# A change to a kernel

A Trainium2 kernel in Tile. Each change is traced through the code before it is run; then its result is given, and at the end why.

## The inputs

From the reference program:

~~~python
D_MODEL = 1024
BATCH = 1
SEQ = 1024
DEPTH = 2
GRID_W = 64
CTX_LEN = 256
N_EVEN = (DEPTH + 1) // 2
N_ODD = DEPTH // 2
D_FF = -(-8 * D_MODEL // (3 * 256)) * 256
RMS_EPS = 1e-6
FOURIER_CH = D_MODEL // 2
FOURIER_GROUPS = 4
FOURIER_GDIM = FOURIER_CH // FOURIER_GROUPS
HY_CH = D_MODEL - FOURIER_CH
HY_ORDER = 2
HY_SHORT = 3
HY_BANDS = 16
HY_EMB = 1 + 2 * HY_BANDS
HY_FILTER_HID = 64
HY_FAST_DECAY = 0.3
HY_SLOW_DECAY = 1.5
HY_DECAY_TARGET = 1e-2
AB_IN = FOURIER_CH + (HY_ORDER + 1) * HY_CH
NA_HEADS = 16
NA_HEAD_DIM = D_MODEL // NA_HEADS
NA_KH_MAX = 8
NA_KW = 16
NA_QCOLS = NA_KW
NA_KCOLS = 2 * NA_KW
kernel_name = "hybrid_fnet_hyena_natten_dit"
_drawn_inputs = setup_inputs
def setup_inputs(seed: int = 0) -> dict:
    key = jax.random.key(seed)
    ks = jax.random.split(key, 26)
    D = D_MODEL
    def nrm(k, shape, s):
        return jax.random.normal(k, shape, jnp.float32) * s
    return {
        "x": nrm(ks[0], (BATCH, SEQ, D), 1.0),
        "c": nrm(ks[1], (BATCH, D), 1.0),
        "ctx": nrm(ks[2], (BATCH, CTX_LEN, D), 1.0),
        "c_ctx": nrm(ks[3], (D,), 1.0),
        "ada_w": nrm(ks[4], (DEPTH, D, 6 * D), 0.5 * D ** -0.5),
        "ada_b": nrm(ks[5], (DEPTH, 6 * D), 0.02),
        "norm1_g": 1.0 + nrm(ks[6], (DEPTH, D), 0.02),
        "norm2_g": 1.0 + nrm(ks[7], (DEPTH, D), 0.02),
        "ffn_w_gate": nrm(ks[8], (DEPTH, D, D_FF), D ** -0.5),
        "ffn_w_up": nrm(ks[9], (DEPTH, D, D_FF), D ** -0.5),
        "ffn_w_down": nrm(ks[10], (DEPTH, D_FF, D), D_FF ** -0.5),
        "ab_w_in": nrm(ks[11], (N_EVEN, D, AB_IN), D ** -0.5),
        "ab_w_out": nrm(ks[12], (N_EVEN, FOURIER_CH + HY_CH, D), D ** -0.5),
        "hy_conv_w": nrm(ks[13], (N_EVEN, HY_SHORT, (HY_ORDER + 1) * HY_CH), HY_SHORT ** -0.5),
        "hy_conv_b": nrm(ks[14], (N_EVEN, (HY_ORDER + 1) * HY_CH), 0.02),
        "hy_f_w1": nrm(ks[15], (N_EVEN, HY_EMB, HY_FILTER_HID), HY_EMB ** -0.5),
        "hy_f_b1": nrm(ks[16], (N_EVEN, HY_FILTER_HID), 0.02),
        "hy_f_freq": 1.0 + nrm(ks[17], (N_EVEN, HY_FILTER_HID), 0.02),
        "hy_f_w2": nrm(ks[18], (N_EVEN, HY_FILTER_HID, HY_FILTER_HID), HY_FILTER_HID ** -0.5),
        "hy_f_b2": nrm(ks[19], (N_EVEN, HY_FILTER_HID), 0.02),
        "hy_f_w3": nrm(ks[20], (N_EVEN, HY_FILTER_HID, 2 * HY_ORDER * HY_CH), HY_FILTER_HID ** -0.5),
        "hy_bias": nrm(ks[21], (N_EVEN, HY_ORDER, HY_CH), 0.5),
        "na_w_qkv": nrm(ks[22], (N_ODD, D, 3 * D), D ** -0.5),
        "na_w_out": nrm(ks[23], (N_ODD, D, D), D ** -0.5),
        "na_rpb": nrm(ks[24], (N_ODD, NA_HEADS, 2 * NA_KH_MAX - 1, 2 * NA_KW - 1), 0.1),
        "final_g": 1.0 + nrm(ks[25], (D,), 0.02),
    }
def setup_inputs(seed=0):
    import zlib
    import numpy as np
    out = dict(_drawn_inputs(seed))
    spreads = {}
    factors = {'norm1_g': 8.0,
     'norm2_g': 6.653,
     'hy_conv_b': 8.0,
     'hy_f_w1': 3.333,
     'hy_f_b1': 8.0,
     'hy_f_freq': 8.0,
     'hy_f_w2': 2.947,
     'hy_f_b2': 8.0,
     'hy_f_w3': 3.165,
     'na_rpb': 8.0,
     'final_g': 2.813}
    for name, (base, spread) in spreads.items():
        noise = np.random.default_rng([zlib.crc32(name.encode()), seed]).standard_normal(out[name].shape)
        drawn = base * np.exp(spread * noise) if base else spread * noise
        out[name] = __import__('jax').numpy.asarray(drawn.astype(out[name].dtype))
    for name, factor in factors.items():
        out[name] = (out[name] * factor).astype(out[name].dtype)
    return out
~~~

## The kernel

This version passes the check below. Parts that the changes do not touch are left out, as marked.

~~~python
import math
from contextlib import ExitStack, nullcontext
import numpy as np
import concourse.bass as bass
import concourse.tile as tile
from concourse import mybir
from concourse.masks import make_identity
F32 = mybir.dt.float32
F32R = mybir.dt.float32r
F16 = mybir.dt.float16
BF16 = mybir.dt.bfloat16
AF = mybir.ActivationFunctionType
# ... lines 13 to 15 left out
P = 128
D = 1024
KB = D // P
# ... lines 19 to 50 left out
def hyena_consts(L):
    f = np.float32
    H = L // 2
    nb = H // P
# ... lines 55 to 75 left out
    kes = ke.copy()
# ... lines 77 to 99 left out
    nb = H // P
# ... lines 101 to 116 left out
    _, c, s, _ = fourier_consts(LAT)
# ... lines 118 to 122 left out
    _, c, s, _ = fourier_consts(CTX)
# ... lines 124 to 162 left out
class Builder:
# ... lines 164 to 192 left out
    def G(self, dt=F32, w=512):
        return self.pg.tile([P, w], dt, tag="g", name=self.nm("g"))
# ... lines 195 to 203 left out
        return self.PQ() if self.pk >= 6 else self.pp.tile([P, 512], F32, tag="ps", name=self.nm("ps"))
    def PP(self):
        return self.pp.tile([P, 512], F32, tag="ps", name=self.nm("ps"))
# ... lines 207 to 216 left out
    def ldr(self, out, in_):
        self.last_ldr = self.nc.gpsimd.dma_start(out, in_).ins
    def tap(self, name, ap):
        if self.taps is not None and name in self.taps:
# ... lines 221 to 223 left out
    def mm(self, o, l, r, st, sp):
        self.nc.tensor.matmul(o, l, r, start=st, stop=sp)
    def split(self, src, hi, lo, pool=False):
        nc = self.nc
        self.last_hi = nc.scalar.copy(hi, src).ins
# ... lines 229 to 236 left out
    def pair3(self):
        self.p3 = (getattr(self, "p3", 0) + 1) % 3
        tags = ("ws", "ws") if self.p3 == 0 else ("wh", "wl")
        return [self.shifted(g, n) for g, n in zip(tags, ("wh", "wl"))]
    def weights(self, src, w=1024, cut=False, keep=None, wide=False, load=None):
        st = self.S4() if wide else self.pw.tile([P, 1024], F32, tag="ws", name=self.nm("ws"))
# ... lines 243 to 249 left out
    def mat(self, w, dt=F32R):
        self.mk ^= 1
        return self.pw.tile([P, w], dt, tag=("wh", "wl")[self.mk], name=self.nm("mat"))
    def cmat(self, w, src, view=None, small=False, shift=False):
        if small:
            st, m = self.S2(F16), self.S2(F32R, w)
            self.ld(view(st[:, :w]) if view else st[:, :w], src)
            self.nc.scalar.copy(m, st[:, :w])
            return m
        st = self.pw.tile([P, w], F16, tag="ws", name=self.nm("cs"))
        self.ld(view(st) if view else st, src)
        if shift:
            self.mk ^= 1
            m = self.shifted(("wh", "wl")[self.mk], "mat", w)
        else:
            m = self.mat(w)
        self.nc.scalar.copy(m, st)
        return m
    def lin(self, wh, wl, off, ks, x, pcs, view=lambda x: x):
        acc = {pc: self.PS() for pc in pcs}
        n = len(ks)
        for i, kb in enumerate(ks):
            sl = slice(off + i * P, off + (i + 1) * P)
            for w, part in ((wh, 0), (wh, 1), (wl, 0)):
                for pc in pcs:
                    self.mm(acc[pc][:, :WID[pc]], w[:, sl], view(x.ap(part, kb, pc)),
                            i == 0 and w is wh and part == 0, i == n - 1 and w is wl)
        return acc
    def new_act(self, pcs=PCS, wide=True, blocks=range(KB)):
        act = Act()
        for pc in (0, 1):
            for b in blocks if pc in pcs else ():
                if wide:
                    t = self.S4(F32R)
                    act.put(0, b, pc, t[:, :512])
                    act.put(1, b, pc, t[:, 512:])
                else:
                    act.put(0, b, pc, self.S2(F32R))
                    act.put(1, b, pc, self.S2(F32R))
        if 2 in pcs:
            bl = list(blocks)
            for i in range(0, len(bl), 2):
                for part in (0, 1):
                    t = self.S2(F32R)
                    for j in range(2):
                        act.put(part, bl[i + j], 2, t[:, j * 256:(j + 1) * 256])
        return act
    def new_half(self, act, keys):
        w = WID[keys[0][1]]
        t = self.S4(F16, 2048) if w == 512 else self.S2(F16, 1024)
        for k in range(4):
            b, pc = keys[k // 2]
            act.put(k % 2, b, pc, t[:, k * w:(k + 1) * w])
    def weights16(self, src, scale, w=1024, cut=False, load=None):
        st = self.pw.tile([P, 1024], F32, tag="ws", name=self.nm("ws"))
        hi, lo = (self.pw.tile([P, 1024], F16, tag=g, name=self.nm(g)) for g in ("wh", "wl"))
        (load or self.ld)(st.rearrange("p (n k) -> p n k", n=4) if cut else st[:, :w], src)
        self.half_split(st[:, :w], scale, hi[:, :w], lo[:, :w])
        return hi, lo
    def setup(self):
        nc, a = self.nc, self.a
        self.ident = self.C(P)
        make_identity(nc, self.ident)
        self.ones = self.C(P)
        nc.vector.memset(self.ones, 1.0)
        self.wcol = self.C(132)
        self.sums_of = self.C(72)
        self.eps = self.C(1)
        nc.vector.memset(self.eps, EPS)
        self.mask = self.C(4)
        self.ld(self.mask, a["mask"])
        self.gs = self.C(40)
        self.ld(self.gs, a["gs"])
    def ada_begin(self):
        nc, a = self.nc, self.a
        self.ada = {(l, c): self.C(48) for l in (0, 1) for c in (0, 1)}
        self.adab = self.C(96)
        self.ld(self.adab, a["ada_b"])
    def ada_first(self):
        nc, a = self.nc, self.a
        cond = self.C(16)
# ... lines 331 to 351 stand in the diff
                nc.vector.tensor_tensor(t[:, sl], col[:, 0:16].rearrange("p (n c) -> p c n", c=2)[:, c],
                                        self.adab[:, sl], ADD)
                if m == 1:
                    nc.vector.scalar_tensor_tensor(t[:, sl], t[:, sl], 1.0, self.gs[:, 0:8], op0=ADD, op1=MUL)
    def load_cond(self, conds=(0, 1), wide=True):
        self.cond, self.condw = [], []
        for nme in [("c", "c_ctx")[i] for i in conds]:
            t = self.S4() if wide else None
            self.condw.append(t)
            t = [t[:, :512], t[:, 512:]] if wide else [self.S2(), self.S2()]
            for j, x in enumerate(t):
                self.ld(x, self.a[nme][:, j * 512:(j + 1) * 512].partition_broadcast(P))
                self.nc.scalar.activation(x, x, AF.Silu)
            self.cond.append(t)
    def ada_group(self, l, m, conds, where):
        nc, a = self.nc, self.a
        for nb in range(m * 8, m * 8 + 8):
            if where == "s2":
                st = [self.S2(), self.S2()]
                for j in (0, 1):
                    self.ld(st[j], a["ada_w"][l, nb, :, j * 512:(j + 1) * 512])
            else:
                t = self.mat(1024, F32) if where == "mat" else self.S4()
                (self.ldr if where == "s4" else self.ld)(t, a["ada_w"][l, nb])
                st = [t[:, :512], t[:, 512:]]
            for c in reversed(conds):
                col = self.ada[(l, c)][:, nb:nb + 1]
                if where != "s2":
                    o = t if c == 0 else self.T(BF16, 1024)
                    nc.vector.tensor_tensor_reduce(o, t, self.condw[c], 1.0, 0.0, MUL, ADD, col)
                    continue
                half = self.pt.tile([P, 2], F32, tag="ah", name=self.nm("ah"))
                for j in (0, 1):
                    o = st[j] if c == 0 else self.T()
                    nc.vector.tensor_tensor_reduce(o, st[j], self.cond[c][j], 1.0, 0.0, MUL, ADD,
                                                   half[:, j:j + 1])
                nc.vector.tensor_tensor(col, half[:, 0:1], half[:, 1:2], ADD)
            yield
        sl = slice(m * 8, m * 8 + 8)
        for c in conds:
            t = self.ada[(l, c)]
            nc.vector.tensor_tensor(t[:, sl], t[:, sl], self.adab[:, l * 48 + m * 8:l * 48 + m * 8 + 8], ADD)
            if m in (1, 4):
                g = (0 if m == 1 else 2) + l
                nc.vector.scalar_tensor_tensor(t[:, sl], t[:, sl], 1.0, self.gs[:, g * 8:g * 8 + 8], op0=ADD, op1=MUL)
    def ada_col(self, l, pc, m, b):
        return self.ada[(l, 1 if pc == 2 else 0)][:, m * 8 + b:m * 8 + b + 1]
    def square(self, x, b, pc):
        nc = self.nc
        w = WID[pc]
        t = self.TK()
        nc.scalar.activation(t[:, :w], x, AF.Square)
        if pc not in self.sq:
            self.sq[pc] = [t[:, :w]]
        else:
            acc = self.sq[pc][0]
            nc.vector.tensor_tensor(acc, acc, t[:, :w], ADD)
    def rms_begin(self, pc, accs=None, c0=0):
        nc = self.nc
        n = WID[pc] // P
        accs = accs or self.sq.pop(pc)
        ps = self.PS() if self.banks == 8 else self.PQ()
        for j in range(n):
            sl = slice(c0 + j * P, c0 + (j + 1) * P)
            for i, acc in enumerate(accs):
                self.mm(ps[:, 2 * j:2 * j + 1], acc[:, sl], self.ones[:, 0:1], i == 0, i == len(accs) - 1)
        c = self.pt.tile([P, 16], F32, tag="st", name=self.nm("st"))
        nc.scalar.activation(c[:, :n], ps[:, :2 * n].rearrange("p (n k) -> p n k", k=2)[:, :, 0], AF.Sqrt,
                             scale=1.0 / D, bias=self.eps)
        nc.vector.reciprocal(c[:, :n], c[:, :n])
        return c
    def rms_end(self, pc, c, copy=True):
        nc = self.nc
        w = WID[pc]
        t = self.T()
        for j in range(w // P):
            nc.scalar.mul(t[:, j * P:(j + 1) * P], self.ident, c[:, j:j + 1])
        ps = self.PS() if self.banks == 8 else self.PQ()
        self.mm(ps[:, :w], self.ones, t[:, :w], True, True)
        if copy:
            nc.scalar.copy(t[:, :w], ps[:, :w])
# ... lines 433 to 456 left out
    def norm(self, h, pcs, l, m, act):
        for pc, r in zip(pcs, self.rms(pcs)):
            for b in range(KB):
                self.norm_block({b: h.ap(0, b, pc)}, b, pc, l, m, act, r)
    def filter_mlp(self):
# ... lines 462 to 489 left out
        for sq, c0, cw in (("l", 0, 512), ("c", 512, 128)):
            ta, tb = self.S2(F32R, cw), self.S2(F32R, cw)
            cs = slice(c0, c0 + cw)
            nc.scalar.copy(ta[0:64], x[0:64, cs])
            nc.vector.tensor_tensor(ta[64:128], x[0:64, cs], ta[0:64].bitcast(F32), SUB)
            nc.scalar.copy(tb[64:128], x[64:128, cs])
# ... lines 496 to 498 left out
        self.ldr(self.sgn, a["sgn"][:, :512])
        self.alt = self.C(4, F32R)
        self.ldr(self.alt, a["sgn"][:, 512:516])
# ... lines 502 to 506 left out
        nb = 4 if sq == "l" else 1
# ... lines 508 to 542 left out
        nb = 4 if sq == "l" else 1
# ... lines 544 to 562 left out
        ps = self.PS()
# ... lines 564 to 572 left out
    def filter_spectrum(self, sq, o, raw):
        nc, a = self.nc, self.a
        nb = 4 if sq == "l" else 1
# ... lines 576 to 582 left out
        nc.scalar.copy(fh[0][0:1, :], re[0:1, :])
# ... lines 584 to 586 left out
        alt, one = self.alt[:, 2:4], self.alt[0:1, 0:2]
# ... lines 588 to 607 left out
        for i in (0, 1, 2, 3):
# ... lines 609 to 631 left out
            for fb in range(nb):
# ... lines 633 to 636 left out
                nc.scalar.copy(t, accs[fb])
# ... lines 638 to 642 left out
        for _ in tot:
# ... lines 644 to 661 left out
    def in_proj(self, u, fill):
# ... lines 663 to 671 left out
        sums, cols = self.sums_of, self.wcol
# ... lines 673 to 693 left out
        for k, nb in enumerate(order):
            stage(k + 3)
            halves(k + 1)
            acc = self.lin(*ready.pop(k), 0, range(KB), u, PCS)
# ... lines 698 to 732 left out
    def hy_forward(self, sq, o):
        nc, a = self.nc, self.a
        PS, T = (self.PS, self.T) if sq == "l" else (self.PQ, self.T)
        nb = 4 if sq == "l" else 1
# ... lines 737 to 739 left out
        for b in range(nb):
            for s in (0, 1):
                ps = PS()
                for cb in range(4):
                    nc.tensor.transpose(ps[:, cb * P:(cb + 1) * P], ab[cb][:, s * H + b * P:s * H + (b + 1) * P],
                                        self.ident)
# ... lines 746 to 750 left out
        for cls in (0, 1):
            for fb in range(nb):
                spec = []
                for i, s in ((cls, cls), (2 + cls, 1 - cls)):
# ... lines 755 to 757 left out
                    for b in range(nb):
                        sl = slice(b * P, (b + 1) * P)
# ... lines 760 to 788 left out
    def hy_inverse(self, sq, o, y):
        nc, a = self.nc, self.a
        PS, T = (self.PS, self.T) if sq == "l" else (self.PQ, self.T)
        nb = 4 if sq == "l" else 1
# ... lines 793 to 797 left out
        for h in range(H // hw):
# ... lines 799 to 805 left out
            def product(part, fi, i, fb, cb):
                kind, cls = (0, i) if i < 2 else (1, i - 2)
                cs = slice(cb * P, (cb + 1) * P)
                for f in range(fb, min(fb + 2, nb)):
                    m = ms[(i, fb)][:, (f % 2) * 512:(f % 2) * 512 + 512]
                    if nb == 4:
                        yh, yl = (q[:, (f % 2) * 512:(f % 2) * 512 + 512][:, cs] for q in Y[(kind, cls, f // 2)])
                        first, last = fi == 0 and f == 0, fi == 1 and f == nb - 1
                        sl = slice(part * 256, part * 256 + 256)
                    else:
                        yh, yl = (q[:, cs] for q in Y[(kind, cls, 0)])
                        first, last = fi == 0 and part == 0, fi == 1 and part == 1
                        sl = slice(0, 256)
# ... lines 819 to 887 left out
    def channels(self, prs, cg, nb, PS):
        outs = []
        for src, off, nbk in ((prs[0], 0, nb), (prs[1], 128, nb), (prs[2], 0, 1)):
            dh, dl = self.S2(F32R, nbk * P), self.S2(F32R, nbk * P)
            for b0 in range(0, nbk, 2):
                bs = range(b0, min(b0 + 2, nbk))
                ps = PS()
                for b in bs:
                    o = ps[:, (b - b0) * 256:(b - b0) * 256 + 256]
                    sl = slice(b * P, (b + 1) * P)
# ... lines 898 to 906 left out
    def fourier_load(self, sq):
        cg = self.S2(F32R)
        self.ldr(cg[:, :256], self.a["cg_" + sq][0])
        self.ldr(cg[:, 256:], self.a["cg_" + sq][1])
# ... lines 911 to 916 left out
        ps = PS()
# ... lines 918 to 932 left out
    def fourier_send(self, prs, cg, g):
        c = 0
        for parts in self.channels(prs, cg, 4, self.PS):
            for t in parts:
                w = t.shape[1]
                self.ldr(self.fd[g][:, c:c + w], t.bitcast(F32))
                c += w
        yield
    def fourier_out(self, oe, oo, raw, H, T):
# ... lines 942 to 944 left out
        nc.scalar.copy(so[:, :H], oo)
# ... lines 946 to 953 left out
    def fourier_l(self, y):
# ... lines 955 to 963 left out
        for i in (0, 1):
            for b in range(4):
                m = self.S4(F32R)
                self.ldr(m[:, :512], a["fc_l"][i, b, 0])
                self.ldr(m[:, 512:], a["fc_l"][i, b, 1])
# ... lines 969 to 971 left out
        for g in range(4):
            ae, ao, am = ops.pop(g)
            ye, yo = self.PS(), self.PS()
            for b in range(4):
                sl = slice(b * P, (b + 1) * P)
                m = mats[(0, b)]
                if b == 0:
                    for j, (xh, xl) in ((0, (ae[0][:, sl], ae[1][:, sl])), (1, am)):
                        c0 = slice(j * 256, j * 256 + 256)
                        c1 = slice(512 + j * 256, 512 + j * 256 + 256)
# ... lines 982 to 1001 left out
    def fourier_c(self, y):
# ... lines 1003 to 1005 left out
        for i in range(3):
            m = self.S2(F32R)
            self.ldr(m[:, :256], a["fc_c"][i, 0])
            self.ldr(m[:, 256:], a["fc_c"][i, 1])
# ... lines 1010 to 1031 left out
    def out_proj(self, wname, y, groups, h, l, m, after, fill):
        nc, a = self.nc, self.a
        todo = [nb for pcs in groups for nb in range(KB)]
# ... lines 1035 to 1039 left out
        for pcs in groups:
            for nb in range(KB):
                wh, wl = ready.pop(0)
                fetch()
                acc = self.lin(wh, wl, 0, range(KB), y, pcs)
# ... lines 1045 to 1064 left out
    def operand_scale(self, l, m, conds):
# ... lines 1066 to 1070 left out
        for c in conds:
            for k in (0, 1):
                j = 2 * c + k
                sl = slice((m + k) * 8, (m + k) * 8 + 8)
# ... lines 1075 to 1092 left out
    def qkv_sums(self):
# ... lines 1094 to 1096 left out
        src += [a[n][b] for n in ("wq", "wk", "w_out2") for b in range(KB)]
        for l, i in ((0, 0), (1, 0), (1, 1)):
            src += [a[n][l, 2 * i + k] for n in ("gate", "up") for k in (0, 1)]
        for j, k in enumerate((32, 33, 34, 35, *range(32), *range(36, 44))):
            t = self.S4()
            self.ldr(t, src[k])
# ... lines 1103 to 1133 left out
        ps = self.PS()
# ... lines 1135 to 1140 left out
    def scale_cols(self, sums, cols, k, n=1):
        nc = self.nc
        ps = self.over_partitions(sums.rearrange("p (i k) -> p i k", i=n))
# ... lines 1144 to 1161 left out
    def wino_second(self, h, l, m, r):
# ... lines 1163 to 1166 left out
        def out(key, j, src):
            hi, lo = self.pair((key, j))
            nc.scalar.copy(hi, src)
# ... lines 1170 to 1212 left out
    def wino_weights(self, key, done=None, half=None):
# ... lines 1214 to 1224 left out
        else:
            st = [self.pw.tile([P, 1024], F32, tag="ws", name=self.nm("ws")), self.S4()]
# ... lines 1227 to 1251 left out
    def wino_steps(self, w, tile, ctile=None):
        nc = self.nc
        def prod(ps, a, b, first):
            for j in range(4):
                (wh, wl), (xh, xl) = w[a], self.X[(b, j)]
                sl = slice(j * P, (j + 1) * P)
                for x, y in ((wh, xh), (wh, xl), (wl, xh)):
                    nc.tensor.matmul(ps, x[:, sl], y, start=first and j == 0 and x is wh and y is xh,
                                     stop=j == 3 and x is wl, skip_group_check=True)
        def snap(ps, tile=tile):
            t = tile()
            nc.scalar.copy(t, ps)
# ... lines 1264 to 1295 left out
    def ffn(self, l, u, h, hs, second, after, keep=None, begun={}):
# ... lines 1297 to 1303 left out
        def sums(i):
# ... lines 1305 to 1316 left out
            for k, x in (("S1", a22), ("S2", a11), ("S3", a21), ("S4", a12)):
                self.ldr(sops[i][k], x)
# ... lines 1319 to 1321 left out
        if u is not None:
            for fb in range(NFB):
# ... lines 1324 to 1327 left out
                ga = self.lin(gh, gl, 0, range(KB), u, (2,))[2]
                ua = self.lin(uh, ul, 0, range(KB), u, (2,))[2]
# ... lines 1330 to 1332 left out
                self.ldr(hidc[fb // 2][:, fb % 2], t[:, :256])
# ... lines 1334 to 1339 left out
        def finish(i, gate):
# ... lines 1341 to 1352 left out
            for k, t in zip(BOPS, (b11, b21, t2, t1, b12, b22, t4)):
                self.ldr(bops[i][k], t)
# ... lines 1355 to 1363 left out
        for i in range(n2):
# ... lines 1365 to 1370 left out
            if g is None:
                g = Steps(self.wino_steps(w, self.G))
# ... lines 1373 to 1400 left out
            t = self.G()
# ... lines 1402 to 1416 left out
        big, sw, sh, both, inv = dc[:, 0:2], dc[:, 2:3], dc[:, 3:4], dc[:, 4:5], dc[:, 5:6]
# ... lines 1418 to 1427 left out
    def down(self, l, scales, bops, sops, hidc, hs, h, todo, after, keep):
# ... lines 1429 to 1432 left out
        sw, sh, both, gcol = scales
        def operands(asrc, bsrc, last):
# ... lines 1435 to 1438 left out
            if last:
                hi, lo = self.S4(F32R), self.S4(F32R)
                nc.scalar.activation(hi[:, :512], fa, AF.Copy, scale=both)
                nc.scalar.copy(hi[:, 512:], fb)
# ... lines 1443 to 1450 left out
        def prods(acc, ops, j, c0, c1, first, last):
            hi, lo = ops
            sl = slice(j * P, (j + 1) * P)
            xs = slice(512 + c0, 512 + c1)
            for k, (x, y) in enumerate(((hi, hi), (hi, lo), (lo, hi))):
                m = nc.tensor.matmul(acc[j][:, c0:c1], x[:, sl], y[:, xs], start=first and k == 0, stop=last and k == 2,
                                     skip_group_check=True)
            return m.ins
        def load_h(nbs, pc):
            for nb in nbs:
                if pc < 2 or nb % 2 == 0:
                    t = self.S2()
                    if pc < 2:
                        self.ldr(t, hs[nb][:, pc * 512:pc * 512 + 512])
                        h.put(0, nb, pc, t)
                    else:
                        for k in (0, 1):
                            self.ldr(t[:, k * 256:k * 256 + 256], hs[nb + k][:, 1024:])
# ... lines 1469 to 1485 left out
        sets = [[self.PP() for _ in range(4)], [self.PP(), self.PP(), self.PQ(), self.PQ()]]
# ... lines 1487 to 1530 left out
        if l == 0:
# ... lines 1532 to 1534 left out
            acc = [self.PP() for _ in range(4)]
            for kb in range(NFB):
                hook(kb)
                if kb in (4, 8, 12, 16):
                    load_h((kb // 2 - 2, kb // 2 - 1), 2)
                t = self.S2(F32R)
                f = t[:, 256:].bitcast(F32)
                with self.follow(self.last_ldr):
                    self.ldr(f, hidc[kb // 2][:, kb % 2])
                self.split(f, t[:, :256], t[:, 256:])
                f = self.pw.tile([P, 1024], F32, tag="ws", name=self.nm("ws")) if kb % 3 < 2 else self.S4()
                wh, wl = self.pair1()
                self.ld(f.rearrange("p (r k) -> p r k", r=2), w[kb].rearrange("r p k -> p r k"))
                self.split(f, wh, wl)
                for nb in range(KB):
                    o = acc[nb // 2][:, nb % 2 * 256:nb % 2 * 256 + 256]
                    with self.follow(end):
                        for k, (x, c) in enumerate(((wh, 0), (wh, 256), (wl, 0))):
                            m = nc.tensor.matmul(o, x[:, nb * P:(nb + 1) * P], t[:, c:c + 256],
                                                 start=kb == 0 and k == 0 and nb % 2 == 0,
                                                 stop=kb == NFB - 1 and k == 2, skip_group_check=True)
                    end = m.ins
            for nb in range(KB):
# ... lines 1558 to 1563 left out
    def halves_ahead(self):
        self.halves = {}
        self.first_scales(1)
        for b in range(KB):
            for n in ("wk", "wq"):
# ... lines 1569 to 1572 left out
                self.ldr(d, t)
                yield
        for b in range(KB):
# ... lines 1576 to 1579 left out
            self.ldr(d, t)
            yield
        nc = self.nc
        for i in (0, 1):
            for m in (0, 1):
# ... lines 1585 to 1593 left out
                self.ldr(d[0], t)
                def op(k, x):
                    t = self.S2(F16, 1024)
                    self.half_split(x, scale, t[:, :512], t[:, 512:])
                    self.ldr(d[1 + k, :, :1024], t)
# ... lines 1599 to 1622 left out
        for _ in range(3):
# ... lines 1624 to 1629 left out
    def values(self, u):
# ... lines 1631 to 1633 left out
        for tbs in ((0, 1, 2, 3), (4, 5, 6, 7, 8, 9)):
            for ch in range(2):
                acc = {tb: self.PS() for tb in tbs}
                for kp in range(4):
                    wh, wl = self.weights16(a["wv"][ch, kp], self.wscale["wv"])
                    with self.follow(self.end if kp == 0 else None):
                        for tb in tbs:
                            pc, off = (2, (tb - 8) * P) if tb >= 8 else (tb // 4, (tb % 4) * P)
                            for j in (0, 1):
                                kb = 2 * kp + j
                                xh, xl = (u.ap(p, kb, pc)[:, off:off + P] for p in (0, 1))
                                h, lo = (w[:, j * 512:(j + 1) * 512] for w in (wh, wl))
                                self.mm(acc[tb], xh, h, kb == 0, False)
                                self.mm(acc[tb], xh, lo, False, False)
                                self.mm(acc[tb], xl, h, False, kb == KB - 1)
                    yield
                for tb in tbs:
                    t = self.T()
                    nc.scalar.copy(t, acc[tb])
# ... lines 1653 to 1665 left out
    def attn_prep(self, pr, u):
# ... lines 1667 to 1670 left out
        def lin(wh, wl, pc, acc, view=lambda x: x):
            acc[pc] = self.PQ()
            for kb in range(KB):
                for w, part in ((wh, 0), (wh, 1), (wl, 0)):
                    self.mm(acc[pc][:, :WID[pc]], w[:, kb * P:(kb + 1) * P], view(u.ap(part, kb, pc)),
                            kb == 0 and w is wh and part == 0, kb == KB - 1 and w is wl)
# ... lines 1677 to 1704 left out
        for pc in (0, 1, 2):
# ... lines 1706 to 1712 left out
            for hd in (0, 1):
                own, other = slice(hd * 64, hd * 64 + 64), slice(64 - hd * 64, 128 - hd * 64)
                dst = kk[hd][:, pc * 512:pc * 512 + w] if pc < 2 else kc[:, hd * 256:hd * 256 + 256]
                if pc < 2:
                    nc.scalar.copy(dst[own], acc[pc][own, :w])
# ... lines 1718 to 1723 left out
        for pc in (0, 1):
# ... lines 1725 to 1730 left out
            for hd in (0, 1):
                own, other = slice(hd * 64, hd * 64 + 64), slice(64 - hd * 64, 128 - hd * 64)
# ... lines 1733 to 1735 left out
                for t in (qh, ql):
                    self.ldr(t[other].bitcast(F32), t[own].bitcast(F32))
# ... lines 1738 to 1772 left out
        for _ in prep:
            pass
    def attn_item(self, head, hd, hf, c0, qs, kk, kc, vt, osb, out):
# ... lines 1776 to 1779 left out
        for i in (0, 1):
            c = c0 + i
            b = self.G(F32, 384)
            self.ldr(b, a["bias"][head, hf, c])
# ... lines 1784 to 1808 left out
        if turned:
            lies, t = self.S2(F16, 1024), self.S2(F16, 1024)
            nc.scalar.copy(lies[:, :512], pc)
# ... lines 1812 to 1814 left out
        for k, src, n in ((1, bias[0], 3), (0, pc, 4), (2, bias[1], 3)):
# ... lines 1816 to 1818 left out
            for j in range(n):
                nc.tensor.transpose(ps[:, j * P:(j + 1) * P], src[:, j * P:(j + 1) * P], self.ident)
            t = self.S2(F16, 1024)
            w = n * P
            nc.scalar.copy(t[:, :w], ps[:, :w])
# ... lines 1824 to 1844 left out
        both = o[:, :130].rearrange("p (i c) -> p i c", c=65)
# ... lines 1846 to 1851 left out
    def attn_out(self, pr, hf, osb):
        nc = self.nc
        ps = self.PS()
        for c in range(4):
            nc.tensor.transpose(ps[:, c * P:(c + 1) * P], osb[:, c * P:(c + 1) * P], self.ident)
        t = self.TK(F16, 1024)
        nc.scalar.copy(t[:, :512], ps)
        nc.vector.tensor_tensor(t[:, 512:], ps, t[:, :512], SUB)
        self.ldr(self.od[pr][hf], t)
    def load_x(self, pc):
        a = self.a
        if pc == 2:
            tiles = []
            for i in range(4):
                t = self.S2()
                self.ld(t, a["ctx_t"][i])
                tiles += [t[:, :256], t[:, 256:]]
            return tiles
        tiles = []
        for b in range(KB):
            t = self.S2()
            self.ld(t, a["x_t"][b][:, pc * 512:pc * 512 + 512])
            tiles.append(t)
        return tiles
    def run(self):
        nc, a = self.nc, self.a
        self.setup()
        self.ada_begin()
        raws = {sq: ({}, {}) for sq in ("l", "c")}
        def weave(main, *others):
            for _ in main:
                for g, n in others:
                    for _ in range(n):
                        next(g, None)
        def drain(g):
            for _ in g:
                pass
        xs, rs = {}, {}
        def norms():
            rows = []
            for i in (8, 9, 0, 1, 2, 3, 4, 5, 6, 7):
                rows.append((i, self.S4()))
                self.ld(rows[-1][1], a["x_row"][i])
            yield
            sq = self.C(10)
            with self.follow(self.last_hi):
                for i, t in rows:
                    nc.scalar.activation(t, t, AF.Square, accum_out=sq[:, i:i + 1])
            nc.scalar.activation(sq, sq, AF.Sqrt, scale=1.0 / D, bias=self.eps)
            nc.vector.reciprocal(sq, sq)
            yield
            for pc in PCS:
                w = WID[pc]
                t = self.T()
                for j in range(w // P):
                    i = OFF.get(pc, LAT) // P + j
                    nc.scalar.mul(t[:, j * P:(j + 1) * P], self.ident, sq[:, i:i + 1])
                ps = self.PS()
                self.mm(ps[:, :w], self.ones, t[:, :w], True, True)
                rs[pc] = self.S2()
                nc.scalar.copy(rs[pc][:, :w], ps[:, :w])
            yield
            x = {}
            def load(b, pc):
                if pc < 2:
                    x[(b, pc)] = self.S2()
                    self.ld(x[(b, pc)], a["x_t"][b][:, pc * 512:pc * 512 + 512])
                elif b % 2 == 0:
                    t = self.S2()
                    self.ld(t, a["ctx_t"][b // 2])
                    x[(b, 2)], x[(b + 1, 2)] = t[:, :256], t[:, 256:]
            seq = [(b, 2) for b in range(KB)] + [(b, pc) for b in range(KB) for pc in (0, 1)]
            ahead = 6
            for b, pc in seq[:ahead]:
                load(b, pc)
            yield
            for k, (b, pc) in enumerate(seq):
                if pc == 0:
                    self.new_half(u, ((b, 0), (b, 1)))
                elif pc == 2 and b % 2 == 0:
                    self.new_half(u, ((b, 2), (b + 1, 2)))
                if k + ahead < len(seq):
                    load(*seq[k + ahead])
                self.norm_half(x[(b, pc)], b, pc, u, rs[pc], self.u0col)
                yield
        u = Act()
        ng = norms()
        mlp, fr = self.filter_mlp(), self.filter_raw("l", raws["l"], (0,))
        next(mlp)
        ada1 = self.ada_first()
        next(ada1)
# ... lines 1943 to 1949 stand in the diff
        for i, _ in enumerate(fr):
            next(ada1, None)
            if i in (0, 4):
                next(ng)
        drain(ada1)
        self.u0col, self.usi = self.operand_scale(0, 0, (0, 1))
        fr = self.filter_raw("l", raws["l"], (1,))
        for i, _ in enumerate(self.filter_spectrum("l", 0, raws["l"][0])):
            if i >= 2:
                next(fr, None)
            if i >= 11:
                next(ng)
        weave(self.filter_spectrum("l", 1, raws["l"][1]), (ng, 1))
        drain(ng)
        self.load_cond()
        ada = (x for m in (2, 3, 4, 5) for x in self.ada_group(0, m, (0, 1), "s4l"))
        filt = (x for g in (self.filter_raw("c", raws["c"]), self.filter_spectrum("c", 0, raws["c"][0]),
                            self.filter_spectrum("c", 1, raws["c"][1])) for x in g)
        for i in range(8):
            self.tap(f"u{i}", u.ap(0, i, 0))
        self.in_proj(u, ((filt, 1), (ada, 2)))
        drain(ada)
        for _ in filt:
            pass
        self.banks = 6
        self.Y = {}
        y = Act()
        def ctx_chain():
            y.t.update(self.new_act(pcs=(2,), blocks=range(4)).t)
            yield from self.fourier_c(y)
            yield from self.hy_forward("c", 0)
            yield from self.hy_inverse("c", 0, None)
            y.t.update(self.new_act(pcs=(2,), blocks=range(4, 8)).t)
            yield from self.hy_forward("c", 1)
            yield from self.hy_inverse("c", 1, y)
        cc = ctx_chain()
        def every(g, n):
            for i, _ in enumerate(g):
                if i % n == n - 1:
                    next(cc, None)
        every(self.hy_forward("l", 0), 99)
        every(self.hy_inverse("l", 0, None), 2)
        every(self.hy_forward("l", 1), 2)
        y.t.update(self.new_act(pcs=(0, 1), wide=False, blocks=range(4, 8)).t)
        fl = self.fourier_l(y)
        for i, _ in enumerate(self.hy_inverse("l", 1, y)):
            if i % 2: next(cc, None)
            if i in (4, 12):
                next(fl)
        drain(cc)
        self.banks = 8
        drain(fl)
        self.banks = 6
        for b in range(8):
            self.tap(f"yl{b}", y.ap(0, b, 0))
            self.tap(f"yc{b}", y.ap(0, b, 2))
        h = Act()
        u = None
        def load_h(pcs):
            for pc in pcs:
                for b, t in enumerate(self.load_x(pc)):
                    h.put(0, b, pc, t)
        uf = Act()
        hs0 = [self.DR([P, 1280]) for _ in range(KB)]
        hs1 = [self.DR([P, 1280]) for _ in range(KB)]
        def spill(h, hs, pcs):
            for pc in pcs:
                for b in range(KB):
                    self.ldr(hs[b][:, pc * 512:pc * 512 + WID[pc]], h.ap(0, b, pc))
        rest = []
        def after1(pcs):
            spill(h, hs0, pcs)
            if 0 in pcs:
                uf.t.update(self.new_act(pcs=(2,)).t)
                rs = self.rms(pcs)
                for b in range(KB):
                    self.norm_block({b: h.ap(0, b, 2)}, b, 2, 0, 3, uf, rs[0])
                load_h((1,))
                self.ucol, self.usi = self.operand_scale(0, 3, (0, 1))
                self.first_scales(0)
# ... lines 2030 to 2038 left out
        hd = [self.DR([P, LAT]) for _ in range(KB)]
        def after2(pc):
# ... lines 2041 to 2044 left out
            for b in range(KB):
# ... lines 2046 to 2056 left out
        for i, _ in enumerate(self.values(u1)):
# ... lines 2058 to 2063 left out
        def load_o(b, pcs, load=None):
            if 0 in pcs:
                ot[b] = self.S4(F16, 2048)
            for pc in pcs:
                t = ot[b][:, pc * 1024:pc * 1024 + 1024]
                (load or self.ldr)(t, self.od[b][pc])
# ... lines 2070 to 2074 left out
        def load_h2(nb, pc):
            t = self.S2()
            self.ldr(t, hd[nb][:, pc * 512:pc * 512 + 512])
# ... lines 2078 to 2080 left out
        def first_part(pc):
            for nb in range(KB):
                wh, wl = (self.pw.tile([P, 1024], F16, tag=g, name=self.nm(g)) for g in ("wh", "wl"))
                for k, x in enumerate((wh, wl)):
                    (self.ld if pc else self.ldr)(x[:, :768], self.halves[("w_out2", nb)][:, k * 1024:k * 1024 + 768])
                acc = self.PQ() if pc == 0 else self.PS()
                for kb in range(6):
                    if pc == 0 and nb == 0:
                        load_o(kb, (0,), self.ld)
                        yield 1
                    if pc == 0 and nb == 2:
                        load_o(kb, (1,), self.ld)
                    if kb == 2:
                        load_h2(nb, pc)
                    for w, part in ((wh, 0), (wh, 1), (wl, 0)):
                        self.mm(acc, w[:, kb * P:(kb + 1) * P], by_row(o.ap(part, kb, pc)),
                                kb == 0 and w is wh and part == 0, kb == 5 and w is wl)
# ... lines 2098 to 2115 left out
        for i, _ in enumerate(first_part(1)):
# ... lines 2117 to 2124 left out
        def scale_out(pc, r):
            w = WID[pc]
            n = 512 // w
            for b0 in range(0, KB, n):
                t = self.G()
# ... lines 2130 to 2133 left out
                (self.ldr if pc == 0 or b0 % 4 else self.ld)(
# ... lines 2135 to 2138 left out
        def after4(pc):
# ... lines 2140 to 2146 left out
            nc.scalar.activation(sq[:, c0:c0 + 256], h4.ap(0, KB - 1, pc), AF.Square)
            yield from scale_out(pc, self.rms_end(pc, self.rms_begin(pc, [self.sq[1][0], sq], c0), False))
        begun = {(0, 0): self.wino_begin(1, 0, 0, self.G)}
# ... lines 2150 to 2152 left out
        begun[(1, 0)] = self.wino_begin(1, 1, 0, self.G, self.TK)
        begun[(1, 1)] = self.wino_begin(1, 1, 1, self.TK, self.S2)
        self.ffn(1, None, h4, hs1, self.wino_second(h2, 1, 3, r1), after4, begun=begun)
def host_layout(i):
    f = {k: np.asarray(v) for k, v in i.items()}
    o = {}
    o["x_t"] = f["x"][0].T.reshape(KB, P, LAT)
# ... lines 2160 to 2163 left out
    o["ada_k"] = f["ada_w"][0, :, :2 * D].reshape(KB, P, 2, D).transpose(2, 0, 1, 3)
    o["cond"] = np.stack([f["c"].reshape(KB, P), f["c_ctx"].reshape(KB, P)], axis=1).transpose(2, 0, 1).reshape(P, 16)
# ... lines 2166 to 2195 left out
    for hf in range(2):
        for r in range(8):
            row = 8 * hf + r
            rs = min(max(row - 4, 0), 8)
            for c in range(4):
                for w in range(16):
                    qc = 16 * c + w
                    ws = min(max(qc - 8, 0), 48)
                    for kr in range(rs, rs + 8):
                        c0 = (kr - 4 * hf) * 32 + ws - KSTART[c]
                        dc = ws - qc + 15
                        bias[:, hf, c, r * 16 + w, c0:c0 + 16] = rpb[:, kr - row + 7, dc:dc + 16]
    o["bias"] = bias
    return {k: _f32(v) for k, v in o.items()}
def kernel(**inputs):
# ... lines 2211 to 2219 left out
    out = nc.dram_tensor("out_t", (KB, P, LAT), F32, kind="ExternalOutput").ap()
# ... lines 2221 to 2226 left out
~~~

## The check

Each version is built for the chip and then run in the instruction-level simulator with its race detector on. The run must end, and the outputs must be finite and agree with the reference within bounds. A version can fail by a data race, a semaphore race, a deadlock, NaN or inf, wrong values, a read of memory that it has not written, or a refusal by the build. The simulator fills memory that was never written with NaN and refuses most reads of bytes that still belong to an earlier tile. Tile gives a tile its slot at its first write; tiles of one tag take their slots in the order in which the code first writes them, while other ready work may be reordered; a deadlock over slots is found when the kernel is built.

## Change 1, to the kernel above

~~~diff
--- before.py
+++ after.py
@@ -331,21 +331,26 @@
         self.ld(cond, a["cond"])
         nc.scalar.activation(cond, cond, AF.Silu)
         yield
+        ps = self.PP()
+        for kb in range(KB):
+            ws = [self.mat(1024, F32) for _ in range(2)]
+            for m in (0, 1):
+                self.ldr(ws[m], a["ada_k"][m, kb])
+            for m in (0, 1):
+                for j in (0, 1):
+                    q = 32 * (2 * m + j)
+                    nc.tensor.matmul(ps[q:q + 2, :], cond[:, 2 * kb:2 * kb + 2], ws[m][:, j * 512:(j + 1) * 512],
+                                     start=kb == 0, stop=kb == KB - 1, skip_group_check=True)
+            yield
+        row = self.G()
         for m in (1, 0):
-            ps = [self.PP(), self.PP()]
-            for kb in range(KB):
-                w = self.mat(1024, F32)
-                self.ldr(w, a["ada_k"][m, kb])
-                for j in (0, 1):
-                    self.mm(ps[j][0:2, :], cond[:, 2 * kb:2 * kb + 2], w[:, j * 512:(j + 1) * 512], kb == 0, kb == KB - 1)
-                yield
             col = self.PS()
             for j in (0, 1):
-                row = self.G()
-                nc.scalar.copy(row[0:2, :], ps[j][0:2, :])
+                q = slice(32 * (2 * m + j), 32 * (2 * m + j) + 2)
+                nc.scalar.copy(row[q, :], ps[q, :])
                 for k in range(4):
                     nb = 4 * j + k
-                    self.mm(col[:, 2 * nb:2 * nb + 2], row[0:2, k * P:(k + 1) * P], self.ident[0:2, 0:2], True, True)
+                    self.mm(col[:, 2 * nb:2 * nb + 2], row[q, k * P:(k + 1) * P], self.ident[q, q], True, True)
             sl = slice(m * 8, m * 8 + 8)
             for c in (0, 1):
                 t = self.ada[(0, c)]
@@ -1943,7 +1948,7 @@
         next(fr)
         next(ng)
         drain(mlp)
-        for _ in range(8):
+        for _ in range(4):
             next(ada1)
         with self.tc.issue_after(self.clamp), self.tc.issue_after(self.sin):
             next(fr)
~~~

### Trace

1. The diff, hunk by hunk.
- Hunk 1a, accumulation in `ada_first`: two `PP()` tiles per m become one tile `ps` (tag "ps", [128, 512] fp32, one bank). The loop runs over kb outside m. Each trip takes two `mat(1024, F32)` tiles (tags "wh"/"wl") and issues four matmuls to partitions q = 0, 32, 64, 96, with `skip_group_check=True`. The yields drop from 16 to 8.
- Hunk 1b, evacuation: one `row` (tag "g") replaces four. Copies go from `ps[q]` to `row[q]`. The transposing matmuls take `row[q, ...]` and `self.ident[q, q]` and write `col` as before.
- Hunk 2, `run`: `range(8)` becomes `range(4)` on `next(ada1)`.

2. Accumulation groups. The outputs are:
- (m=0, j=0): partitions 0:2
- (0, 1): 32:34
- (1, 0): 64:66
- (1, 1): 96:98

All use columns 0:512 of one bank, 512 × 4 = 2048 bytes. At kb=0 all four carry `start`; at kb=3 none; at kb=7 all carry `stop`. Does the second `start` clear the first group's bits? The Trainium skill, PSUM — Partial Sum Buffer, states that such a matmul clears the bank only on the 32-partition quadrants it writes, and that groups in different quadrants are independent. M=2 writes one quadrant, and `q = 32 * (2 * m + j)` gives each group its own. The sums survive. The operands `cond` and `ws[m]` start at partition 0 with K=128, so these are column tiles on disjoint partitions, which may share a bank.

3. Weight tiles. `mat` flips `self.mk` on each call, so `ws[0]` and `ws[1]` take different tags, one slot each per trip. Both loads are written before the four matmuls that free them, and neither load waits on anything inside its trip. The total stays at 16 calls, so the parity of `mk` at the end is unchanged. `ada_k` is `transpose(2, 0, 1, 3)`, shape [2, KB, P, D]; `[m, kb]` is [128, 1024], the same index as before. The pool depths are left out.

4. Values. `ps[32(2m+j) + c, n]` holds the sum over kb for condition c and column j·512 + n of group m, as `ps[j][c, n]` did per m. The transposing matmul gives `col[p, 2nb + c'] = Σ_c row[q+c, kP+p] · ident[q+c, q+c']`. `ident[q, q]` is a 2×2 diagonal block of the identity, so `col` has its old layout. The later `rearrange("p (n c) -> p c n", c=2)` reads what it read before.

5. Who writes `row` and `ps` before reads? The copy writes `row[q, :]`, two partitions by 512 columns, and the matmuls read only `row[q, k*P:(k+1)*P]`, k = 0..3. The copy reads `ps[q, :]`, written at kb=0. No unwritten partition is touched. The first copy is traced after all 32 matmuls on that tile, and Tile orders a ScalarE access against TensorE writes of the same bank. All starts lie at 0, 32, 64 or 96. Input and output of each copy start on the same partition.

6. Generator count. `next(ada1)` before the hunk consumes the yield after the Silu. Four calls run kb 0..3. The loop `next(ada1, None)` has a default and `drain(ada1)` finishes the rest, so no StopIteration escapes. Before, the ninth resume emitted the m=1 tail; now both tails come after kb=7. Their first printed reader, `operand_scale(0, 0, (0, 1))`, follows `drain(ada1)`. One "ps" slot is held across the interleaved work instead of two, which lowers the pressure on that tag. `filter_raw` is left out.

7. The transposing matmuls and their row tiles. The Trainium skill, TensorE: Matmul & The Clock Gate, states that the row tile follows the start partition of the operands, and that small-K matmuls on distinct row groups run concurrently, starting a few nanoseconds apart. K is 2 here.
- Before: all eight matmuls into `col` read partitions 0:2, one row tile.
- m=1, j=0: operands at partition 64, writing `col[:, 0:8]` in four pieces.
- m=1, j=1: operands at partition 96, writing `col[:, 8:16]`.
- m=0: row tiles 0 and 32, into a second `col`.

`col = self.PS()` is taken once per m, outside `for j in (0, 1)`. Each matmul has M=128 and writes all four quadrants. Two different row tiles therefore write the same bank × quadrant. The Trainium skill, PSUM — Partial Sum Buffer, states that different row tiles may not access one bank at once, that software must synchronise them, and that at 1–2 fp32 columns the measured result is silently wrong sums. These outputs are 2 columns wide.

8. Does any wait separate j=0 from j=1? The j=1 matmuls read `row[96:98]`, so they wait on the second ScalarE copy. That copy writes the same tile `row` that the j=0 matmuls read, but on partitions 96:98 against 64:66. The bytes are disjoint, so there is no true write-after-read hazard. Both copies read `ps` from the same engine, which involves no TensorE completion after kb=7. Between two TensorE writes Tile gives queue order only, which is not enough across row tiles. In-order start and finish does not exclude overlap in flight. On TensorE the neighbours are `col[:, 6:8]` (row tile 64) and `col[:, 8:10]` (row tile 96), with no yield between them. A chain would exist only if Tile tracked `row` as a whole tile; the printed lines do not show this, and the Trainium skill does not say. In the old code each j had a fresh `row`, and one row tile needed no such chain. For m=0 the same pair recurs at row tiles 0 and 32.

9. Other neighbours. The m=0 matmuls write a new `col` while VectorE reads the m=1 `col`. Two live tiles take separate banks, and a reused slot waits for release. `self.mm` with start and stop on each 2-column piece clears bits, not data, so earlier pieces stay readable. The "g" tag now needs one slot for the whole tail, fewer allocations than before.

10. Weighing. Accumulation, layout, first writes and slots close in steps 2 to 6. The operands sit at legal start partitions, so a refusal by the build is possible but not shown by any printed line. The fault that remains is in steps 7 and 8: matmuls from row tiles 64 and 96 write one PSUM bank of `col` with no completion wait between them. It lies in every schedule, first in the m=1 tail. The forecast is a PSUM bank conflict reported as a data race.

Verdict before the run: it fails with a data race (chance of passing: 22 in 100).

### Result

The version failed with a data race.

~~~text
PsumBankConflict: PSUM bank conflict (core 0): PE WRITE(ps_111_347) and the earlier PE WRITE(ps_111_347) both use PSUM bank 4, partitions 0-31, and nothing orders them: the earlier instruction is PE instruction #68 and engine PE is only synchronized with PE instructions through #64. PSUM collision: two Tensor Engine matmuls from different row tiles (stationary operands at SBUF partitions 64 and 96, tiling mode 32x128) write the same PSUM bank quadrant (partitions 0-127 and 0-127) without ordering. The PE array runs different row tiles of one tiling mode concurrently; on trn2 this is NRT error 1004 (PSUM_COLLISION) at 4 or more fp32 columns per matmul and silently wrong sums at 1-2 columns.
Prior Instruction I-352 :  PE Matmult out=[dt.float32@ps_111_347_set+6:[[512, 128], [1, 2]]] in=[dt.float32@c_1_86_set+8256:[[128, 2], [1, 2]], dt.float32@g_110_346_set+33152:[[512, 2], [1, 128]]] start_tensor_calc=True stop_tensor_calc=True tile_size=(32, 128) tile_position=(64, 0) 
Current Instruction I-354 :  PE Matmult wait:S[Activation_49]>=35 out=[dt.float32@ps_111_347_set+8:[[512, 128], [1, 2]]] in=[dt.float32@c_1_86_set+12384:[[128, 2], [1, 2]], dt.float32@g_110_346_set+49152:[[512, 2], [1, 128]]] start_tensor_calc=True stop_tensor_calc=True tile_size=(32, 128) tile_position=(96, 0) 
~~~

## Trying a fix

Steps 7 and 8 of the trace found this fault. I-352 reads `row` at partition 64 and I-354 at 96. Both write `ps_111_347`, the `col` of m=1, in bank 4, and PE instruction #68 is ordered only through #64. All transposing matmuls need one row tile: `row[0:2]` restores it, without splitting `col` or its readers.

~~~diff
--- before.py
+++ after.py
@@ -348,8 +348,8 @@
             for j in (0, 1):
                 q = slice(32 * (2 * m + j), 32 * (2 * m + j) + 2)
-                nc.scalar.copy(row[q, :], ps[q, :])
+                nc.vector.tensor_copy(row[0:2, :], ps[q, :])
                 for k in range(4):
                     nb = 4 * j + k
-                    self.mm(col[:, 2 * nb:2 * nb + 2], row[q, k * P:(k + 1) * P], self.ident[q, q], True, True)
+                    self.mm(col[:, 2 * nb:2 * nb + 2], row[0:2, k * P:(k + 1) * P], self.ident[0:2, 0:2], True, True)
             sl = slice(m * 8, m * 8 + 8)
             for c in (0, 1):
~~~

Every matmul into `col` now reads partitions 0:2, so both j use row tile 0 and queue order suffices. The single bank of `ps` and the single `row` stay. Each later copy overwrites `row[0:2]`, so it must wait for four matmuls, an overlap that Tile tracks. The new risk is a VectorE copy whose input starts at 32, 64 or 96 and whose output starts at 0; the printed `ta[64:128]` subtraction already crosses quadrants. Slot counts do not grow. Chance of passing: 88 in 100.

The patched version passed the check.

The pass confirms the cure: all reads of `row` start at partition 0, and the copy across quadrants builds. It was not run on a chip. It gives up the overlap of a later copy with the earlier matmuls on `row`. The cause misreads "only synchronized with PE instructions through #64": #68 is the earlier write, which that synchronization does not reach. Nor do "all transposing matmuls" need one row tile: one per `col` is enough, and different row tiles would be safe with a bank each or with a completion wait between their writes. No other printed place needs mending.

## Why change 1 failed

The rule comes from the Trainium skill, PSUM — Partial Sum Buffer: different row tiles of one tiling mode may not write one bank × quadrant at once, and queue order does not separate them. Before the change these matmuls all read partitions 0:2, one row tile, where queue order suffices. A chip would be harmed: at 2 columns the same page reports silently wrong sums when the writes overlap.

The trace in hindsight. Steps 7 and 8 decided it, naming `col[:, 6:8]` and `col[:, 8:10]` at row tiles 64 and 96, the pair in the message. The result settles two doubts: the build accepted the operands at partitions 64 and 96 (step 10), and no whole-tile chain through `row` ordered the second write after the first (step 8, left open as unprinted). The report does not show the recurrence at row tiles 0 and 32 for m=0; the patched version lacks it. That version keeps the four quadrant groups of step 2, and its pass is a simulator result. Steps 3 and 6 rested on left-out pool depths and `filter_raw`.

To carry over. When a change moves the SBUF operands of small-K matmuls to different start partitions (0, 32, 64, 96), check whether those matmuls still write one PSUM bank on the same quadrants with no completion wait or drain between them; queue order on TensorE does not separate different row tiles of one tiling mode.
